# Clearing the tail blocks of the expert output buffer at start-up, and reworking the GpSimd queue's waits ahead of its indirect DMAs

A Trainium2 kernel in raw Bass, reviewed for correctness before it was run.

## The reference

~~~python
import math
import jax
import jax.numpy as jnp
from jax import lax
import numpy as np
D_MODEL = 1024
BATCH = 1
SEQ = 512
DEPTH = 2
GRID_W = 64
CTX_LEN = 256
HG_HEADS = 4
HG_DK = 128
HG_DV = 128
HG_WIDTH = HG_HEADS * HG_DK
HG_VWIDTH = HG_HEADS * HG_DV
F_MIN = 1e-30
RET_HEADS = 4
RET_DK = 128
RET_DV = 256
RET_QK = RET_HEADS * RET_DK
RET_V = RET_HEADS * RET_DV
ROPE_BASE = 10000.0
CHUNK = 64
N_GROUPS = 4
EXPERTS_PER_GROUP = 8
N_EXPERTS = N_GROUPS * EXPERTS_PER_GROUP
TOP_K = 2
D_EXPERT = 256
MOE_BLOCK = 128
N_MOD = 6
EPS = 1e-6
IN_SIZES = (HG_WIDTH, HG_WIDTH, HG_WIDTH, HG_VWIDTH, HG_VWIDTH, RET_QK, RET_QK, RET_V, RET_V, D_MODEL, D_MODEL)
D_IN = sum(IN_SIZES)
IN_SPLITS = tuple(int(s) for s in np.cumsum(IN_SIZES)[:-1])
kernel_name = 'hybrid_hgrn2_retention_hmoe_block'
def rms_norm(a, w):
    a32 = a.astype(jnp.float32)
    out = a32 * lax.rsqrt(jnp.mean(a32 * a32, axis=-1, keepdims=True) + EPS) * w.astype(jnp.float32)
    return out.astype(a.dtype)
def modulate(h, shift, scale):
    return h * (1 + scale) + shift
def heads(a, n_heads):
    b, l, w = a.shape
    return a.reshape(b, l, n_heads, w // n_heads).transpose(0, 2, 1, 3)
def merge_heads(o):
    b, h, l, dh = o.shape
    return o.transpose(0, 2, 1, 3).reshape(b, l, h * dh)
def rope_1d(x, pos):
    d = x.shape[-1]
    inv = ROPE_BASE ** (-jnp.arange(0, d, 2, dtype=jnp.float32) / d)
    ang = pos.astype(jnp.float32)[:, None] * inv
    cos, sin = jnp.cos(ang), jnp.sin(ang)
    x1, x2 = jnp.split(x.astype(jnp.float32), 2, axis=-1)
    return jnp.concatenate([x1 * cos - x2 * sin, x1 * sin + x2 * cos], axis=-1).astype(x.dtype)
def rope_2d(x, row_pos, col_pos):
    xr, xc = jnp.split(x, 2, axis=-1)
    return jnp.concatenate([rope_1d(xr, row_pos), rope_1d(xc, col_pos)], axis=-1)
def chunk_recurrence(q, k, v, log_f, s0):
    b_, h_, t_, _ = q.shape
    dv = v.shape[-1]
    dg = log_f.shape[-1]
    n = t_ // CHUNK
    def blocks(a):
        return jnp.moveaxis(a.astype(jnp.float32).reshape(b_, h_, n, CHUNK, a.shape[-1]), 2, 0)
    mask = jnp.tril(jnp.ones((CHUNK, CHUNK), dtype=bool))[:, :, None]
    def step(s, xs):
        qc, kc, vc, gc = xs
        b = jnp.cumsum(gc, axis=2)
        b_last = b[:, :, -1:, :]
        o_inter = jnp.einsum('bhtd,bhde->bhte', qc * jnp.exp(b), s)
        diff = b[:, :, :, None, :] - b[:, :, None, :, :]
        rel = jnp.where(mask, jnp.exp(jnp.minimum(diff, 0.0)), 0.0)
        if dg == 1:
            scores = jnp.einsum('bhtd,bhsd->bhts', qc, kc) * rel[..., 0]
        else:
            scores = jnp.einsum('bhtd,bhsd,bhtsd->bhts', qc, kc, rel)
        o = o_inter + jnp.einsum('bhts,bhse->bhte', scores, vc)
        s_new = s * jnp.exp(b_last[:, :, 0, :])[..., None] + jnp.einsum('bhsd,bhse->bhde', kc * jnp.exp(b_last - b), vc)
        return s_new, o
    s_fin, o = lax.scan(step, s0, (blocks(q), blocks(k), blocks(v), blocks(log_f)))
    return jnp.moveaxis(o, 0, 2).reshape(b_, h_, t_, dv), s_fin
def flip_seq(a):
    return jnp.flip(a, axis=2)
def two_way(ctx_in, lat_in):
    qc, kfc, kbc, vc, gfc, gbc = ctx_in
    ql, kfl, kbl, vl, gfl, gbl = lat_in
    b_, h_, _, dk = qc.shape
    s0 = jnp.zeros((b_, h_, dk, vc.shape[-1]), jnp.float32)
    oc_f, sc_f = chunk_recurrence(qc, kfc, vc, gfc, s0)
    oc_b, sc_b = chunk_recurrence(flip_seq(qc), flip_seq(kbc), flip_seq(vc), flip_seq(gbc), s0)
    ol_f, _ = chunk_recurrence(ql, kfl, vl, gfl, sc_f)
    ol_b, _ = chunk_recurrence(flip_seq(ql), flip_seq(kbl), flip_seq(vl), flip_seq(gbl), sc_b)
    return oc_f + flip_seq(oc_b), ol_f + flip_seq(ol_b)
def hgrn_lower_bounds(logits):
    p = jax.nn.softmax(logits.astype(jnp.float32), axis=0)
    return jnp.clip(jnp.cumsum(p, axis=0) - p[0], 0.0, 1.0 - 1e-6)
def hgrn_forget(z, lb):
    z = z.astype(jnp.float32)
    sig = jax.nn.sigmoid(z)
    f = lb + (1 - lb) * sig
    log_f = jnp.log(jnp.maximum(f, F_MIN))
    k = (1 - lb) * (1 - sig)
    return heads(k, HG_HEADS), heads(log_f, HG_HEADS)
def token_mixer(h, lc, row_pos, col_pos, w_in, lb_f, lb_b, hg_norm_w, ret_logit, ret_gn_w, w_o_hg, w_o_ret, w_out):
    b_, l_, _ = h.shape
    t_ = l_ - lc
    proj = h @ w_in
    hq, hf_f, hf_b, hi, hg, rq, rk, rv, rg, ga, gb = jnp.split(proj, IN_SPLITS, axis=-1)
    q_hg = heads(jax.nn.silu(hq), HG_HEADS) * (HG_DK ** -0.5)
    i_hg = heads(hi, HG_HEADS)
    k_f, lf_f = hgrn_forget(hf_f, lb_f)
    k_b, lf_b = hgrn_forget(hf_b, lb_b)
    parts = (q_hg, k_f, k_b, i_hg, lf_f, lf_b)
    o_hg_c, o_hg_l = two_way([p[:, :, :lc] for p in parts], [p[:, :, lc:] for p in parts])
    o_hg = jnp.concatenate([o_hg_c, o_hg_l], axis=2)
    o_hg = o_hg * lax.rsqrt(jnp.mean(o_hg * o_hg, axis=-1, keepdims=True) + EPS)
    o_hg = merge_heads(o_hg) * hg_norm_w.astype(jnp.float32) * jax.nn.silu(hg.astype(jnp.float32))
    y_hg = o_hg.astype(h.dtype) @ w_o_hg
    q_r = heads(rq, RET_HEADS) * (RET_DK ** -0.5)
    k_r = heads(rk, RET_HEADS)
    v_r = heads(rv, RET_HEADS)
    q_c, q_l = q_r[:, :, :lc], rope_2d(q_r[:, :, lc:], row_pos, col_pos)
    k_c, k_l = k_r[:, :, :lc], rope_2d(k_r[:, :, lc:], row_pos, col_pos)
    log_gamma = jax.nn.log_sigmoid(ret_logit.astype(jnp.float32))
    def decay(direction, length):
        return jnp.broadcast_to(log_gamma[direction][None, :, None, None], (b_, RET_HEADS, length, 1))
    o_r_c, o_r_l = two_way([q_c, k_c, k_c, v_r[:, :, :lc], decay(0, lc), decay(1, lc)],
                           [q_l, k_l, k_l, v_r[:, :, lc:], decay(0, t_), decay(1, t_)])
    o_r = jnp.concatenate([o_r_c, o_r_l], axis=2)
    mu = jnp.mean(o_r, axis=-1, keepdims=True)
    var = jnp.mean(jnp.square(o_r - mu), axis=-1, keepdims=True)
    o_r = merge_heads((o_r - mu) * lax.rsqrt(var + EPS)) * ret_gn_w.astype(jnp.float32)
    o_r = o_r * jax.nn.silu(rg.astype(jnp.float32))
    y_ret = o_r.astype(h.dtype) @ w_o_ret
    y = (jax.nn.sigmoid(ga) * y_hg + jax.nn.sigmoid(gb) * y_ret) @ w_out
    return y[:, :lc], y[:, lc:]
def hierarchical_moe(h, wg, bg, we, be, w_gate, w_up, w_down):
    n_tok, d = h.shape
    h32 = h.astype(jnp.float32)
    g_logits = h32 @ wg.astype(jnp.float32) + bg.astype(jnp.float32)
    g_prob = jax.nn.softmax(g_logits, axis=-1)
    grp = jnp.argmax(g_logits, axis=-1)
    g_val = jnp.take_along_axis(g_prob, grp[:, None], axis=1)
    e_logits = (h32 @ we.astype(jnp.float32) + be.astype(jnp.float32)).reshape(n_tok, N_GROUPS, EXPERTS_PER_GROUP)
    e_in_grp = jnp.take_along_axis(e_logits, grp[:, None, None], axis=1)[:, 0]
    top_val, top_idx = lax.top_k(e_in_grp, TOP_K)
    weights = g_val * jax.nn.softmax(top_val, axis=-1)
    expert = grp[:, None] * EXPERTS_PER_GROUP + top_idx
    n_assign = n_tok * TOP_K
    flat_e = expert.reshape(-1)
    flat_tok = jnp.repeat(jnp.arange(n_tok), TOP_K)
    flat_w = weights.reshape(-1)
    order = jnp.argsort(flat_e)
    e_sorted = flat_e[order]
    tok_sorted = flat_tok[order]
    counts = jnp.bincount(flat_e, length=N_EXPERTS)
    padded = ((counts + MOE_BLOCK - 1) // MOE_BLOCK) * MOE_BLOCK
    seg_start = jnp.cumsum(counts) - counts
    pad_end = jnp.cumsum(padded)
    pad_start = pad_end - padded
    dest = pad_start[e_sorted] + (jnp.arange(n_assign) - seg_start[e_sorted])
    n_blocks = (n_assign + N_EXPERTS * (MOE_BLOCK - 1) + MOE_BLOCK - 1) // MOE_BLOCK
    buf_tok = jnp.full((n_blocks * MOE_BLOCK,), n_tok, jnp.int32).at[dest].set(tok_sorted.astype(jnp.int32))
    block_expert = jnp.minimum(jnp.searchsorted(pad_end, jnp.arange(n_blocks) * MOE_BLOCK, side='right'), N_EXPERTS - 1)
    h_pad = jnp.concatenate([h, jnp.zeros((1, d), h.dtype)], axis=0)
    x_blocks = h_pad[buf_tok].reshape(n_blocks, MOE_BLOCK, d)
    def expert_block(args):
        xb, e = args
        return (jax.nn.silu(xb @ w_gate[e]) * (xb @ w_up[e])) @ w_down[e]
    y_buf = lax.map(expert_block, (x_blocks, block_expert)).reshape(n_blocks * MOE_BLOCK, d)
    y_assign = y_buf[dest] * flat_w[order][:, None].astype(h.dtype)
    return jax.ops.segment_sum(y_assign, tok_sorted, num_segments=n_tok)
def setup_inputs(seed: int = 0) -> dict:
    key = jax.random.key(seed)
    ks = jax.random.split(key, 26)
    f32 = jnp.float32
    d = D_MODEL
    def nrm(k, shape, scale):
        return jax.random.normal(k, shape, f32) * scale
    base_decay_logit = jnp.asarray(np.log(2.0 ** (5 + np.arange(RET_HEADS)) - 1.0), f32)
    return {
        'x': nrm(ks[0], (BATCH, SEQ, d), 1.0),
        'c': nrm(ks[1], (BATCH, d), 1.0),
        'ctx': nrm(ks[2], (BATCH, CTX_LEN, d), 1.0),
        'c_ctx': nrm(ks[3], (d,), 1.0),
        'w_mod': nrm(ks[4], (DEPTH, d, N_MOD * d), 0.5 * d ** -0.5),
        'b_mod': nrm(ks[5], (DEPTH, N_MOD * d), 0.02),
        'norm_mix_w': 1.0 + nrm(ks[6], (DEPTH, d), 0.05),
        'norm_ffn_w': 1.0 + nrm(ks[7], (DEPTH, d), 0.05),
        'w_in': nrm(ks[8], (DEPTH, d, D_IN), d ** -0.5),
        'hgrn_lb_logits': nrm(ks[9], (2, DEPTH, HG_WIDTH), 1.0),
        'hgrn_norm_w': 1.0 + nrm(ks[10], (DEPTH, HG_VWIDTH), 0.05),
        'ret_decay_logit': base_decay_logit + nrm(ks[11], (DEPTH, 2, RET_HEADS), 0.1),
        'ret_gn_w': 1.0 + nrm(ks[12], (DEPTH, RET_V), 0.05),
        'w_o_hgrn': nrm(ks[13], (DEPTH, HG_VWIDTH, d), HG_VWIDTH ** -0.5),
        'w_o_ret': nrm(ks[14], (DEPTH, RET_V, d), RET_V ** -0.5),
        'w_out': nrm(ks[15], (DEPTH, d, d), d ** -0.5),
        'router_group_w': nrm(ks[16], (DEPTH, d, N_GROUPS), d ** -0.5),
        'router_group_b': nrm(ks[17], (DEPTH, N_GROUPS), 0.01),
        'router_expert_w': nrm(ks[18], (DEPTH, d, N_EXPERTS), d ** -0.5),
        'router_expert_b': nrm(ks[19], (DEPTH, N_EXPERTS), 0.01),
        'expert_w_gate': nrm(ks[20], (DEPTH, N_EXPERTS, d, D_EXPERT), d ** -0.5),
        'expert_w_up': nrm(ks[21], (DEPTH, N_EXPERTS, d, D_EXPERT), d ** -0.5),
        'expert_w_down': nrm(ks[22], (DEPTH, N_EXPERTS, D_EXPERT, d), D_EXPERT ** -0.5),
        'final_norm_w': 1.0 + nrm(ks[23], (d,), 0.05),
    }
def reference(x, c, ctx, c_ctx, w_mod, b_mod, norm_mix_w, norm_ffn_w, w_in, hgrn_lb_logits, hgrn_norm_w,
              ret_decay_logit, ret_gn_w, w_o_hgrn, w_o_ret, w_out, router_group_w, router_group_b,
              router_expert_w, router_expert_b, expert_w_gate, expert_w_up, expert_w_down, final_norm_w):
    b_, t_, d = x.shape
    lc = ctx.shape[1]
    ROWS = t_ // GRID_W
    row_pos = jnp.repeat(jnp.arange(ROWS), GRID_W)
    col_pos = jnp.tile(jnp.arange(GRID_W), ROWS)
    lb_fwd = hgrn_lower_bounds(hgrn_lb_logits[0])
    lb_bwd = hgrn_lower_bounds(hgrn_lb_logits[1])
    silu_c = jax.nn.silu(c)
    silu_cc = jax.nn.silu(c_ctx)
    for layer in range(DEPTH):
        mod_x = (silu_c @ w_mod[layer] + b_mod[layer])[:, None, :]
        mod_c = (silu_cc @ w_mod[layer] + b_mod[layer])[None, None, :]
        sh1x, sc1x, g1x, sh2x, sc2x, g2x = jnp.split(mod_x, N_MOD, axis=-1)
        sh1c, sc1c, g1c, sh2c, sc2c, g2c = jnp.split(mod_c, N_MOD, axis=-1)
        h = jnp.concatenate([modulate(rms_norm(ctx, norm_mix_w[layer]), sh1c, sc1c),
                             modulate(rms_norm(x, norm_mix_w[layer]), sh1x, sc1x)], axis=1)
        y_c, y_x = token_mixer(h, lc, row_pos, col_pos, w_in[layer], lb_fwd[layer], lb_bwd[layer],
                               hgrn_norm_w[layer], ret_decay_logit[layer], ret_gn_w[layer],
                               w_o_hgrn[layer], w_o_ret[layer], w_out[layer])
        x = x + g1x * y_x
        moe_args = (router_group_w[layer], router_group_b[layer], router_expert_w[layer], router_expert_b[layer],
                    expert_w_gate[layer], expert_w_up[layer], expert_w_down[layer])
        h_x = modulate(rms_norm(x, norm_ffn_w[layer]), sh2x, sc2x)
        if layer < DEPTH - 1:
            ctx = ctx + g1c * y_c
            h_c = modulate(rms_norm(ctx, norm_ffn_w[layer]), sh2c, sc2c)
            tokens = jnp.concatenate([h_c, h_x], axis=1).reshape(-1, d)
            y = hierarchical_moe(tokens, *moe_args).reshape(b_, lc + t_, d)
            ctx = ctx + g2c * y[:, :lc]
            x = x + g2x * y[:, lc:]
        else:
            y = hierarchical_moe(h_x.reshape(-1, d), *moe_args).reshape(b_, t_, d)
            x = x + g2x * y
    return rms_norm(x, final_norm_w)
_drawn_inputs = setup_inputs
def setup_inputs(seed=0):
    import zlib
    import numpy as np
    out = dict(_drawn_inputs(seed))
    spreads = {}
    factors = {'hgrn_lb_logits': 6.256,
     'hgrn_norm_w': 4.887,
     'ret_gn_w': 4.771,
     'router_group_b': 45.223,
     'router_expert_b': 22.775,
     'norm_ffn_w': 2.721}
    for name, (base, spread) in spreads.items():
        noise = np.random.default_rng([zlib.crc32(name.encode()), seed]).standard_normal(out[name].shape)
        drawn = base * np.exp(spread * noise) if base else spread * noise
        out[name] = jnp.asarray(drawn.astype(out[name].dtype))
    for name, factor in factors.items():
        out[name] = (out[name] * factor).astype(out[name].dtype)
    return out
~~~

## The kernel before

This version passed the check below.

Parts that the change does not touch are left out, as marked.

~~~python
from contextlib import ExitStack
import concourse.bass as bass
from concourse import mybir
F32 = mybir.dt.float32
BF16 = mybir.dt.bfloat16
I32 = mybir.dt.int32
U32 = mybir.dt.uint32
ALU = mybir.AluOpType
ACT = mybir.ActivationFunctionType
AX = mybir.AxisListType
P = 128
D = 1024
KD = D // P
LAT, CTX = 512, 256
TOK = CTX + LAT
TT = TOK // P
DEPTH = 2
SEG = ((0, CTX, 1), (CTX, TOK, 0))
HEADS = 4
DV = 256
C = 64
LEVELS = 6
PART = 256
NPART = TOK // PART
UNITS = HEADS * 2 * NPART
EPS = 1e-6
F_MIN = 1e-30
QSCALE = float(P) ** -0.5
NG, NPG = 4, 8
NE = NG * NPG
DE = 256
BLK = 128
TOPK = 2
NBMAX = NE + TOPK * TOK // BLK
NBMAX += NBMAX % 2
CAP = NBMAX * BLK
XW = TOK + P
GROUPS = [("ff", 512, 0), ("fb", 1024, 0), ("q", 0, 0), ("v", 1536, 1), ("g", 2048, 0),
          ("rq", 2560, 0), ("rk", 3072, 0), ("rv0", 3584, 1), ("rv1", 4096, 1), ("rg0", 4608, 0), ("rg1", 5120, 0),
          ("ga0", 5632, 0), ("ga1", 6144, 0), ("gb0", 6656, 0), ("gb1", 7168, 0)]
NHG = 5
TILES = [(g, m) for g, (_, _, tm) in enumerate(GROUPS) for m in range(TT // 2 if tm else 4)]
TILES_HG = sum(1 for g, _ in TILES if g < NHG)
STEPS = len(TILES) - TILES_HG
SCR = {"rq": 0, "rk": 4, "rg0": 8, "rg1": 12, "ga0": 16, "ga1": 20, "gb0": 24, "gb1": 28}
UNIT_AT = {u * STEPS // UNITS: u for u in range(UNITS)}
NMOD = 6 * D // 512
USES = NMOD + len(GROUPS) + 4
V_BMOD, V_MIX, V_FFN, V_HGN, V_GN, V_FIN, V_RB, V_LB, V_N = 0, 48, 56, 64, 68, 76, 84, 85, 101
PER_LAYER = {}
# ... lines 51 to 67 left out
def build(nc, a):
    with ExitStack() as ctx:
        def sb(name, shape, dt=F32):
            return ctx.enter_context(nc.sbuf_tensor(name, shape, dt))
        sems = {}
        def sem(name):
            if name not in sems:
                sems[name] = ctx.enter_context(nc.semaphore(name))
            return sems[name]
        def after(name, L, n):
            return sem(name), L * PER_LAYER.get(name, 0) + n
        xT = sb("xT", [P, KD, TOK])
        hT = sb("hT", [P, KD, TOK])
        ring = sb("ring", [P, 2, KD, 512])
        cst = sb("cst", [P, 2 * P + 2 * 7 * C])
        ident, meanw = cst[:, 0:P], cst[:, P:2 * P]
        masks = [cst[:, 2 * P + i * 7 * C:2 * P + (i + 1) * 7 * C].rearrange("p (l t) -> p l t", l=7) for i in range(2)]
        eps = sb("eps", [P, 1])
        ccrow = sb("ccrow", [16, P])
        cT = sb("cT", [P, 16])
        vrow = sb("vrow", [V_N, P])
        vec = sb("vec", [P, V_N])
        modT = sb("modT", [P, 48, 2])
        amod = sb("amod", [P, 2, KD, 2])
        lbm = sb("lbm", [P, 4, 8])
        dec = sb("dec", [P, 6, 8])
        wrt = sb("wrt", [P, KD, NG + NE])
        AR = 29000
        arena = sb("arena", [P, AR])
        def ar(off, n, **kw):
            assert off + n <= AR
# ... lines 99 to 103 left out
        hq = ar(0, 3072, a=4)
        sig = [ar(3072, 3072, a=4), ar(6144, 3072, a=4)]
        hv = ar(9216, 3072, a=TT)
        hgate = ar(12288, 3072, a=4)
        E = ar(15360, 8 * PART, a=8)
        QL = ar(17408, 7 * PART, a=7)
        KL = ar(19200, 7 * PART, a=7)
        Pc = ar(20992, 4 * (C + 1), a=4)
        ff = ar(21252, PART)
        kk = ar(21508, PART)
        gg = ar(21764, 4 * (C + 1), a=4)
        keep = ar(22024, 4 * (C + 1), a=4)
        msk = ar(22284, 7 * C, a=7)
        scT = ar(22732, C)
        kTs = ar(22796, P)
        S = ar(22924, 3 * P, a=3)
        oacc = ar(23308, TT * P, a=TT)
        stage = [ar(24076, 1024), ar(25100, 1024)]
        junk = ar(26124, P)
        ss = ar(26252, 16)
        rgate = ar(15360, 6144, a=8)
        rqk = [ar(0, 1536, a=2), ar(1536, 1536, a=2)]
        rv = [ar(3072, 1536, a=TT), ar(4608, 1536, a=TT)]
        rtmp = ar(6144, LAT)
        PT = ar(6656, 3584)
        Wd = ar(10240, XW)
        Dc = ar(11136, XW)
        rc = ar(21504, 2 * LAT + P + 3 * XW)
        cosT, sinT, perm = rc[:, 0:512], rc[:, 512:1024], rc[:, 1024:1152]
        XX, XP, XN = [rc[:, 1152 + i * XW:1152 + (i + 1) * XW] for i in range(3)]
        on = ar(25344, 512, a=2)
        wtmp = ar(25856, XW)
        dtmp = ar(26752, XW)
        rst = ar(27648, 64)
        merged = ar(0, 6144, a=8)
        gab = [ar(6144, 1536, a=2), ar(7680, 1536, a=2)]
        ytmp = ar(9216, TOK)
        WE = [ar(i * 6144, 6144) for i in range(2)]
        XB = [ar(12288 + i * 1024, 1024) for i in range(2)]
        XT = [ar(14336 + i * 1024, 1024, a=8) for i in range(2)]
        sg = [ar(16384 + i * 256, 256) for i in range(2)]
        hid = [ar(16896 + i * 256, 256) for i in range(2)]
        hidT = [ar(17408 + i * 256, 256, a=2) for i in range(2)]
        YB = [ar(17920 + i * 1024, 1024) for i in range(2)]
        mc = ar(20000, P + NBMAX * NE + NE + NBMAX)
        tri, jm = mc[:, 0:P], mc[:, P:P + NBMAX * NE].rearrange("p (j e) -> p j e", e=NE)
        io = mc[:, P + NBMAX * NE:P + NBMAX * NE + NE]
        lgT = ar(21700, TOK)
        Lg = ar(22470, TT * 36, a=TT)
        ro = ar(22700, 2300)
        hstg = [ar(25000, 1024), ar(26024, 1024)]
        trib = sb("trib", [P, 2 * P], BF16)
        Mb = sb("Mb", [P, TT, NE], BF16)
        u8 = sb("u8", [P, 2 * TT, 8], U32)
        slots = sb("slots", [P, 4, TT], U32)
        tokid = sb("tokid", [P, TT], I32)
        idx0 = sb("idx0", [P, NBMAX], I32)
        idxs = sb("idxs", [P, NBMAX], I32)
        idxc = sb("idxc", [P, 2], I32)
        ebi = sb("ebi", [1, NBMAX + 2], I32)
        ps = ctx.enter_context(nc.psum_tensor("ps", [P, 8, 512], F32))
        def pair(b):
            return ps[:, b:b + 2, :].rearrange("p b n -> p (b n)")
        def tokens(b):
            return pair(b)[:, 256:1024]
        def dram(name, shape, dt=F32):
            return nc.dram_tensor(name, shape, dt, kind="Internal").ap()
        scr = dram("scr", (32, P, TOK))
        scrv = dram("scrv", (TOK, 1024))
        hrow = dram("hrow", (TOK, D))
        yrow = dram("yrow", (CAP, D))
        idxd = [dram(f"idxd{i}", (CAP, 1), I32) for i in range(DEPTH)]
        def uses(L):
            out = [a["w_mod"][L][:, g * 512:(g + 1) * 512] for g in range(NMOD)]
            out += [a["w_in"][L][:, c:c + 512] for _, c, _ in GROUPS]
            out += [a[n][L][:, c:c + 512] for n in ("w_o_ret", "w_out") for c in (0, 512)]
            return [x.rearrange("(k p) n -> p k n", p=P) for x in out]
        def used(L, n):
            if n < NMOD:
                return after("mod_mm", L, n + 1)
            n -= NMOD
            if n < len(GROUPS):
                return after("proj_mm", L, 1 + max(i for i, (g, _) in enumerate(TILES) if g == n))
            n -= len(GROUPS)
            return after("y_mm", L, 4 * (n + 1)) if n < 2 else after("out_mm", L, 4 * (n - 1))
        stream = [(L, n, x) for L in range(DEPTH) for n, x in enumerate(uses(L))]
        def ring_ready(eng, L, n):
            i = L * USES + n
            eng.wait_ge(sem(f"ring{i % 2}"), 16 * (i // 2 + 1))
        def reg_wait(eng, s, v, least=1):
            eng.wait_ge(s, v)
            if not isinstance(v, int):
                eng.wait_ge(s, least)
        def ret_transposes(pe, L, i):
            pe.wait_ge(*after("ro_ev", L, i + 1))
            if i >= 2:
                pe.wait_ge(*after("rg_done", L, i - 1))
            for e in range(2):
                mm = pe.transpose(ps[:, 6 + i % 2, e * P:(e + 1) * P], on[:, i % 2, e * P:(e + 1) * P], ident)
            mm.then_inc(sem("roT_mm"), 1)
        def head_gate(dve, L, h):
            dve.wait_ge(*after("oT_mm", L, h + 1))
            dve.scalar_tensor_tensor(out=hgate[:, h, :], in0=pair(6)[:, 0:TOK], scalar=vec[:, V_HGN + h:V_HGN + h + 1],
# ... lines 207 to 217 left out
        def _(sp):
# ... lines 219 to 231 left out
            for L in range(DEPTH):
# ... lines 233 to 250 left out
                for k, (g, m) in enumerate(TILES):
                    i = k - TILES_HG
                    if i >= 0:
                        sp.wait_ge(*after("proj_ev", L, k + 1))
                        name, _, tm = GROUPS[g]
                        if tm:
                            c0 = 512 if name == "rv1" else 0
                            dst = scrv[2 * m * P:(2 * m + 2) * P, c0:c0 + 512].rearrange("(b p) n -> p b n", p=P)
                            src = stage[i % 2].rearrange("p (b n) -> p b n", b=2)
                        else:
                            dst, src = scr[SCR[name] + m], stage[i % 2][:, 0:TOK]
                        sp.dma_start(dst, src).then_inc(sem(f"spill{i % 2}"), 16)
                    if k + 1 == len(TILES) or TILES[k + 1][0] != g:
# ... lines 264 to 298 left out
                sp.wait_ge(*after("plan", L, 1))
                npairs = sp.value_load(ebi[0:1, NBMAX:NBMAX + 1], min_val=NE // 2, max_val=NBMAX // 2)
                last = sp.value_load(ebi[0:1, NBMAX + 1:NBMAX + 2], min_val=NE - 2, max_val=NBMAX - 2)
                def weights(i, b, which):
                    e = sp.value_load(ebi[0:1, bass.ds(2 * i + b, 1)], min_val=0, max_val=NE - 1)
# ... lines 304 to 314 left out
                def stores(i, b, j):
                    reg_wait(sp, sem(f"yev_a{L}"), 2 * i + b + 1)
                    reg_wait(sp, sem(f"yev_v{L}"), 2 * i + b + 1)
                    dst = yrow[bass.ds(j * BLK, BLK), :]
                    sp.dma_start(dst, YB[b]).then_inc(sem(f"yst{b}_{L}"), 16)
                for b in range(2):
                    weights(0, b, 0)
                    weights(0, b, 1)
                with sp.Fori(1, npairs) as i:
                    for b in range(2):
                        weights(i, b, 0)
# ... lines 326 to 328 left out
                for b in range(2):
                    sp.wait_ge(sem(f"yev_a{L}"), last + b + 1)
                    sp.wait_ge(sem(f"yev_v{L}"), last + b + 1)
                    sp.dma_start(yrow[bass.ds((last + b) * BLK, BLK), :], YB[b]).then_inc(sem(f"yst{b}_{L}"), 16)
            for t in range(LAT // P):
                sp.wait_ge(sem("o_ev"), t + 1)
# ... lines 335 to 338 left out
        def _(pe):
# ... lines 340 to 359 left out
            for L in range(DEPTH):
# ... lines 361 to 534 left out
                pe.wait_ge(*after("hstg", L, TT))
                npairs = pe.value_load(ebi[0:1, NBMAX:NBMAX + 1], min_val=NE // 2, max_val=NBMAX // 2)
                def blocks(i):
                    first = isinstance(i, int)
                    for b in range(2):
                        j = 2 * i + b
                        reg_wait(pe, sem(f"xg{b}_{L}"), 16 * i + 16, 16)
                        if not first or b:
                            reg_wait(pe, sem(f"xt_a{L}"), j)
                            reg_wait(pe, sem(f"xt_v{L}"), j)
                        for k in range(KD):
                            mm = pe.transpose(pair(0)[:, k * P:(k + 1) * P], XB[b][:, k:D:KD], ident)
                        mm.then_inc(sem(f"xt_mm{L}"), 1)
                    for b in range(2):
                        j = 2 * i + b
                        reg_wait(pe, sem(f"wgu{b}_{L}"), 32 * i + 32, 32)
                        reg_wait(pe, sem(f"xt_a{L}"), j + 1)
                        reg_wait(pe, sem(f"xt_v{L}"), j + 1)
                        for k in range(KD):
                            mm = pe.matmul(ps[:, 2 + b, :], XT[b][:, k, :], WE[b][:, k * 512:(k + 1) * 512], start=k == 0,
                                           stop=k == KD - 1)
                        mm.then_inc(sem(f"g_mm{L}"), 1)
                    for b in range(2):
                        j = 2 * i + b
                        reg_wait(pe, sem(f"hid{L}"), j + 1)
                        for k in range(2):
                            mm = pe.transpose(ps[:, 4, k * P:(k + 1) * P], hid[b][:, k:DE:2], ident)
                        mm.then_inc(sem(f"ht_mm{L}"), 1)
                        reg_wait(pe, sem(f"hidT{L}"), j + 1)
                        reg_wait(pe, sem(f"wd{b}_{L}"), 16 * i + 16, 16)
                        if not first or b:
                            reg_wait(pe, sem(f"yev_a{L}"), j)
                            reg_wait(pe, sem(f"yev_v{L}"), j)
                        for n in range(2):
                            for k in range(2):
# ... lines 570 to 573 left out
                blocks(0)
                with pe.Fori(1, npairs) as i:
                    blocks(i)
                for t in range(TT):
# ... lines 578 to 594 left out
        def _(act):
# ... lines 596 to 602 left out
                    act.activation(hT[:, m, :], xT[:, m, :], ACT.Square).then_inc(sem(f"sq{tag}"), 1)
            def norm_rstd(tag, L):
                act.wait_ge(*after(f"ms{tag}", L, 1))
                link(act.activation(rstd, tokens(0), ACT.Ln, bias=eps[:]))
                act.activation(rstd, rstd, ACT.Exp, scale=-0.5).then_inc(sem(f"rstd{tag}"), 1)
            def norm_shift(tag, L, shift, T=SEG):
                n = 0
                for m in range(KD):
                    for s0, s1, s in T:
                        n += 1
                        act.wait_ge(*after(f"hm{tag}", L, n))
                        act.activation(hT[:, m, s0:s1], hT[:, m, s0:s1], ACT.Identity,
                                       bias=modT[:, shift * 8 + m, s:s + 1]).then_inc(sem(f"h{tag}"), 1)
            act.wait_ge(sem("init"), 1)
            act.wait_ge(sem("cc_mm"), 1)
            act.activation(cT[:], ps[:, 7, 0:16], ACT.Silu).then_inc(sem("cT"), 1)
            act.wait_ge(sem("cT"), 1)
            act.activation(eps[:], eps[:], ACT.Copy).then_inc(sem("cT"), 1)
            for L in range(DEPTH):
                for g in range(NMOD):
                    act.wait_ge(*after("mod_mm", L, g + 1))
                    act.activation(mrow[0:2, g * 512:(g + 1) * 512], ps[0:2, 4 + g % 2, :], ACT.Copy).then_inc(sem("mod_ev"), 1)
                act.wait_ge(*after("pre", L, 3))
                act.activation(lbm[:, 0, :], lbm[:, 0, :], ACT.Exp).then_inc(sem("pre_a"), 1)
                act.activation(lbm[:, 1, :], lbm[:, 1, :], ACT.Exp).then_inc(sem("pre_a"), 1)
                link(act.activation(dec[:, 1, :], dec[:, 1, :], ACT.Exp, scale=-1.0))
                act.activation(dec[:, 1, :], dec[:, 1, :], ACT.Ln, bias=1.0).then_inc(sem("pre_a"), 1)
                act.wait_ge(sem("x_cp"), KD)
                if L:
                    act.wait_ge(*after("x_end", L - 1, KD * TT))
                norm_squares("_mix", L)
                norm_rstd("_mix", L)
                act.wait_ge(*after("amod", L, 1))
                norm_shift("_mix", L, 0)
                def unit_log(u):
                    act.wait_ge(*after("f", L, u + 1))
                    act.activation(gg[:, :, 1:C + 1], ff.rearrange("p (c t) -> p c t", t=C), ACT.Ln).then_inc(sem("lnf"), 1)
                def unit_exp(u):
                    act.wait_ge(*after("dd", L, u + 1))
                    act.activation(E, E, ACT.Exp).then_inc(sem("ee"), 1)
                def head_norm(h):
                    act.wait_ge(*after("o_evh", L, 12 * (h + 1)))
                    for t in range(TT):
                        link(act.activation(junk, oacc[:, t, :], ACT.Square, accum_out=ss[:, t:t + 1]))
                    link(act.activation(ss[:, 8:8 + TT], ss[:, 0:TT], ACT.Ln, scale=1.0 / P, bias=eps[:]))
                    act.activation(ss[:, 8:8 + TT], ss[:, 8:8 + TT], ACT.Exp, scale=-0.5).then_inc(sem("hr"), 1)
                for k, (g, m) in enumerate(TILES):
                    name, _, tm = GROUPS[g]
                    b = 2 * (k % 2)
                    st = k - TILES_HG
                    if st == 0:
                        unit_log(0)
                        unit_exp(0)
                    act.wait_ge(*after("proj_mm", L, k + 1))
                    src = tokens(b)
                    if name in ("ff", "fb"):
                        ins = act.activation(sig[name == "fb"][:, m, :], src, ACT.Sigmoid)
                    elif name == "q":
                        ins = act.activation(hq[:, m, :], src, ACT.Silu)
                    elif name == "g":
                        ins = act.activation(hgate[:, m, :], src, ACT.Silu)
                    elif name == "v":
                        ins = act.activation(hv[:, 2 * m:2 * m + 2, :], ps[:, b:b + 2, :], ACT.Copy)
                    else:
                        if st >= 2:
                            act.wait_ge(*after(f"spill{st % 2}", L, 16 * (st // 2)))
                        fn = {"rg": ACT.Silu, "ga": ACT.Sigmoid, "gb": ACT.Sigmoid}.get(name[:2], ACT.Copy)
                        if tm:
                            ins = act.activation(stage[st % 2], pair(b), fn)
                        else:
                            ins = act.activation(stage[st % 2][:, 0:TOK], src, fn, scale=QSCALE if name == "rq" else 1.0)
                    ins.then_inc(sem("proj_ev"), 1)
                    if st in UNIT_AT:
                        u = UNIT_AT[st]
                        if u + 1 < UNITS:
                            unit_log(u + 1)
                            unit_exp(u + 1)
                        if u % 6 == 5:
                            head_norm(u // 6)
                act.wait_ge(*after("rc_ld", L, 32))
                act.wait_ge(*after("hgate", L, HEADS))
                for h in range(HEADS):
                    lf, lb = dec[:, 3, h:h + 1], dec[:, 3, 4 + h:5 + h]
                    if h:
                        act.wait_ge(*after("rsc_ev", L, 8 * h))
                    act.activation(Wd, XP, ACT.Exp, scale=lf).then_inc(sem("dt"), 1)
                    act.activation(wtmp, XN, ACT.Exp, scale=lb).then_inc(sem("dt"), 1)
                    act.activation(Dc, XX, ACT.Exp, scale=lf, bias=dec[:, 4, h:h + 1]).then_inc(sem("dt"), 1)
                    act.activation(dtmp, XX, ACT.Exp, scale=dec[:, 5, 4 + h:5 + h], bias=dec[:, 4, 4 + h:5 + h]).then_inc(sem("dt"), 1)
                    for t in range(TT):
                        i = TT * h + t
                        act.wait_ge(*after("rvar", L, i + 1))
                        r = rst[:, 32 + 4 * (i % 2):33 + 4 * (i % 2)]
                        link(act.activation(r, rst[:, 17 + 4 * (i % 2):18 + 4 * (i % 2)], ACT.Ln, bias=eps[:]))
                        act.activation(r, r, ACT.Exp, scale=-0.5).then_inc(sem("rr"), 1)
                act.wait_ge(*after("x_mid", L, 2 * KD))
                norm_squares("_ffn", L)
                norm_rstd("_ffn", L)
                norm_shift("_ffn", L, 3)
                act.wait_ge(*after("lg_mm", L, 1))
                act.activation(lgT[0:36, :], tokens(2)[0:36, :], ACT.Identity, bias=vec[0:36, V_RB:V_RB + 1]).then_inc(sem("lgT"), 1)
                for t in range(TT):
                    act.wait_ge(*after("hrow_mm", L, t + 1))
# ... lines 706 to 711 left out
                act.wait_ge(*after("plan", L, 1))
                npairs = act.value_load(ebi[0:1, NBMAX:NBMAX + 1], min_val=NE // 2, max_val=NBMAX // 2)
                def blocks(i):
                    first = isinstance(i, int)
                    for b in range(2):
                        j = 2 * i + b
                        if not first:
                            reg_wait(act, sem(f"g_mm{L}"), j - 1)
                        reg_wait(act, sem(f"xt_mm{L}"), j + 1)
                        act.activation(XT[b][:, 0:4, :], ps[:, 0, :].rearrange("p (k t) -> p k t", k=4), ACT.Copy).then_inc(sem(f"xt_a{L}"), 1)
                    for b in range(2):
                        j = 2 * i + b
                        if not first:
                            reg_wait(act, sem(f"hid{L}"), j - 1)
                        reg_wait(act, sem(f"g_mm{L}"), j + 1)
                        act.activation(sg[b], ps[:, 2 + b, 0:DE], ACT.Silu).then_inc(sem(f"sg{L}"), 1)
                    for b in range(2):
                        j = 2 * i + b
                        if not first:
                            reg_wait(act, sem(f"yst{b}_{L}"), 16 * i, 16)
                        reg_wait(act, sem(f"d_mm{L}"), j + 1)
                        act.activation(YB[b][:, 0:512], ps[:, 5, :], ACT.Copy).then_inc(sem(f"yev_a{L}"), 1)
                blocks(0)
                with act.Fori(1, npairs) as i:
                    blocks(i)
            act.wait_ge(*after("x_end", DEPTH - 1, KD * TT))
# ... lines 738 to 745 left out
        def _(dve):
# ... lines 747 to 764 left out
            for L in range(DEPTH):
# ... lines 766 to 971 left out
                sl = r_(1410, 4 * TT, a=4)
                ebf = r_(1440, NBMAX + 2)
                link(dve.memset(pad, -3.0e38))
                link(dve.tensor_copy(pad[:, :, 0:NG], Lg[:, :, 0:NG]))
# ... lines 976 to 1019 left out
                for n in range(1, TT):
                    link(dve.tensor_scalar(bs, cnt, float(n * BLK), None, ALU.is_gt))
                    link(dve.tensor_tensor(nb, nb, bs, ALU.add))
                link(dve.tensor_tensor_scan(inc, one32, nb, 0.0, ALU.mult, ALU.add))
                link(dve.tensor_tensor(bs, inc, nb, ALU.subtract))
                for c0 in range(0, NBMAX, NBMAX // 2):
                    n2 = NBMAX // 2
                    jt = r_(1500, n2 * NE, a=n2)
                    link(dve.tensor_tensor(jt, jm[:, c0:c0 + n2, :], inc.unsqueeze(1).to_broadcast([P, n2, NE]), ALU.is_ge))
                    link(dve.tensor_reduce(ebf[:, c0:c0 + n2], jt, AX.X, ALU.add))
                link(dve.tensor_scalar(ebf[:, 0:NBMAX], ebf[:, 0:NBMAX], float(NE - 1), None, ALU.min))
                hb = mc[:, P + NBMAX * NE + NE:P + NBMAX * NE + NE + NBMAX]
                link(dve.tensor_tensor(hb, hb, inc[:, NE - 1:NE].to_broadcast([P, NBMAX]), ALU.is_lt))
                link(dve.tensor_reduce(ebf[:, NBMAX:NBMAX + 1], hb[:, 0:NBMAX:2], AX.X, ALU.add))
                link(dve.tensor_scalar(ebf[:, NBMAX + 1:NBMAX + 2], ebf[:, NBMAX:NBMAX + 1], 2.0, -2.0, ALU.mult, ALU.add))
                dve.tensor_copy(ebi[0:1, :], ebf[0:1, :]).then_inc(sem("plan"), 1)
                for i, O in enumerate((O1, O2)):
                    for dst, tab in ((rk, rank), (bb, bs.unsqueeze(1).to_broadcast([P, TT, NE]))):
                        t4 = tmp4.rearrange("p (a b) -> p a b", a=TT)
                        link(dve.tensor_tensor(t4, O, tab, ALU.mult))
                        link(dve.tensor_reduce(dst[:, i, :], t4, AX.X, ALU.add))
                link(dve.tensor_scalar(rj, rk, float(BLK), None, ALU.is_ge))
                for n in range(2, TT):
                    link(dve.tensor_scalar(t6, rk, float(n * BLK), None, ALU.is_ge))
                    link(dve.tensor_tensor(rj, rj, t6, ALU.add))
                link(dve.tensor_tensor(bb, bb, rj, ALU.add))
                link(dve.tensor_scalar(rj, rj, float(-BLK), None, ALU.mult))
                link(dve.tensor_tensor(rk, rk, rj, ALU.add))
                link(dve.tensor_scalar(t6, bb, float(BLK), None, ALU.mult))
                link(dve.tensor_tensor(sl[:, 0:2, :], t6, rk, ALU.add))
                link(dve.tensor_scalar(t6, rk, float(NBMAX), None, ALU.mult))
                link(dve.tensor_tensor(sl[:, 2:4, :], t6, bb, ALU.add))
                dve.tensor_copy(slots[:], sl).then_inc(sem("slots"), 1)
                npairs = dve.value_load(ebi[0:1, NBMAX:NBMAX + 1], min_val=NE // 2, max_val=NBMAX // 2)
                def blocks(i):
                    first = isinstance(i, int)
                    for b in range(2):
                        j = 2 * i + b
                        if not first:
                            reg_wait(dve, sem(f"g_mm{L}"), j - 1)
                        reg_wait(dve, sem(f"xt_mm{L}"), j + 1)
                        dve.tensor_copy(XT[b][:, 4:8, :], ps[:, 1, :].rearrange("p (k t) -> p k t", k=4)).then_inc(sem(f"xt_v{L}"), 1)
                    for b in range(2):
                        j = 2 * i + b
                        reg_wait(dve, sem(f"sg{L}"), j + 1)
                        if not first:
                            reg_wait(dve, sem(f"ht_mm{L}"), j - 1)
                        dve.tensor_tensor(hid[b], ps[:, 2 + b, DE:2 * DE], sg[b], ALU.mult).then_inc(sem(f"hid{L}"), 1)
                    for b in range(2):
                        j = 2 * i + b
                        reg_wait(dve, sem(f"ht_mm{L}"), j + 1)
                        dve.tensor_copy(hidT[b], ps[:, 4, 0:256].rearrange("p (k t) -> p k t", k=2)).then_inc(sem(f"hidT{L}"), 1)
                        if not first:
                            reg_wait(dve, sem(f"yst{b}_{L}"), 16 * i, 16)
                        reg_wait(dve, sem(f"d_mm{L}"), j + 1)
                        dve.tensor_copy(YB[b][:, 512:1024], ps[:, 6, :]).then_inc(sem(f"yev_v{L}"), 1)
                blocks(0)
                with dve.Fori(1, npairs) as i:
                    blocks(i)
                for t in range(TT):
                    s = 1 if t < CTX // P else 0
                    dve.wait_ge(*after(f"yg{t % 2}", L, 32 * (t // 2 + 1)))
                    if t >= 2:
                        dve.wait_ge(*after("yc_mm", L, t - 1))
                    y = WE[t % 2]
                    dve.tensor_scalar(XB[t % 2], y[:, 0:D], w12[:, 0, t:t + 1], None, ALU.mult).then_inc(sem("yc"), 1)
                    dve.wait_ge(*after("yc", L, 2 * t + 1))
                    dve.scalar_tensor_tensor(out=XB[t % 2], in0=y[:, D:2 * D], scalar=w12[:, 1, t:t + 1], in1=XB[t % 2],
                                             op0=ALU.mult, op1=ALU.add).then_inc(sem("yc"), 1)
                    dve.wait_ge(*after("yc_mm", L, t + 1))
                    for m in range(KD):
                        x = xT[:, m, t * P:(t + 1) * P]
                        dve.scalar_tensor_tensor(out=x, in0=pair(2 * (t % 2))[:, m * P:(m + 1) * P], scalar=modT[:, 40 + m, s:s + 1],
                                                 in1=x, op0=ALU.mult, op1=ALU.add).then_inc(sem("x_end"), 1)
                dve.wait_ge(*after("x_end", L, KD * TT))
                dve.memset(gg[:, 0, 0:1], 0.0).then_inc(sem("final_vec"), 1)
                dve.wait_ge(*after("final_vec", L, 1))
            dve.wait_ge(sem("rstd_fin"), 1)
            for m in range(KD):
                for s0, s1, s in SEG:
                    dve.scalar_tensor_tensor(out=hT[:, m, s0:s1], in0=xT[:, m, s0:s1], scalar=vec[:, V_FIN + m:V_FIN + m + 1],
                                             in1=rstd[:, s0:s1], op0=ALU.mult, op1=ALU.mult).then_inc(sem("h_fin"), 1)
        @block.gpsimd
        def _(pool):
            pool.iota(tokid[:], pattern=[[P, TT]], base=0, channel_multiplier=1).then_inc(sem("tokid"), 1)
            for L in range(DEPTH):
                pool.memset(idx0[:], 0).then_inc(sem("idx0"), 1)
                for u in range(UNITS):
                    h, d, n, part = unit(u)
                    pool.wait_ge(*after("ee", L, u + 1))
                    pool.wait_ge(*after("k", L, u + 1))
                    if u:
                        pool.wait_ge(*after("o_mmh", L, 2 * u))
                    pool.tensor_tensor(KL, E[:, 1 - d:8 - d, :], kk.unsqueeze(1).to_broadcast([P, 7, PART]),
                                       ALU.mult).then_inc(sem("kl"), 1)
                pool.wait_ge(*after("slots", L, 1))
                pool.wait_ge(*after("idx_clr", L, 16))
                pool.wait_ge(sem("tokid"), 1)
                for t in range(TT):
                    for i in range(2):
                        pool.indirect_dma_start(
                            out=idxd[L], out_offset=bass.IndirectOffsetOnAxis(ap=slots[:, 2 + i, t:t + 1], axis=0),
                            in_=tokid[:, t:t + 1], in_offset=None).then_inc(sem("idx_sc"), 16)
                pool.wait_ge(*after("idxs", L, 16))
                for i in range(2):
                    pool.wait_ge(*after(f"hrow{i}", L, 16 * (TT // 2)))
                npairs = pool.value_load(ebi[0:1, NBMAX:NBMAX + 1], min_val=NE // 2, max_val=NBMAX // 2)
                def blocks(i):
                    for b in range(2):
                        j = 2 * i + b
                        if not isinstance(i, int):
                            reg_wait(pool, sem(f"xt_mm{L}"), j - 1)
                        pool.tensor_copy(idxc[:, b:b + 1], idxs[:, bass.ds(j, 1)]).then_inc(sem(f"idxc{L}"), 1)
                        reg_wait(pool, sem(f"idxc{L}"), j + 1)
                        pool.indirect_dma_start(
                            out=XB[b], out_offset=None, in_=hrow,
                            in_offset=bass.IndirectOffsetOnAxis(ap=idxc[:, b:b + 1].bitcast(U32), axis=0)).then_inc(sem(f"xg{b}_{L}"), 16)
                blocks(0)
                with pool.Fori(1, npairs) as i:
                    blocks(i)
                for b in range(2):
                    reg_wait(pool, sem(f"yst{b}_{L}"), 16 * npairs, 16)
                for t in range(TT):
                    if t >= 2:
                        pool.wait_ge(*after("yc", L, 2 * (t - 1)))
                    for i in range(2):
                        pool.indirect_dma_start(
                            out=WE[t % 2][:, i * D:(i + 1) * D], out_offset=None, in_=yrow,
                            in_offset=bass.IndirectOffsetOnAxis(ap=slots[:, i, t:t + 1], axis=0)).then_inc(sem(f"yg{t % 2}"), 16)
def HEADS_S(u, n):
    scan, part = divmod(u, NPART)
    return 13 * scan + 1 + 4 * part + n
SCORES = [(s, CTX, TOK) for s in range(0, TOK, P)] + [(s, 0, CTX) for s in range(0, CTX, P)]
PT_AT = [sum(q1 - q0 for _, q0, q1 in SCORES[:n]) for n in range(len(SCORES))]
_INS = ["x", "c", "ctx", "c_ctx", "w_mod", "b_mod", "norm_mix_w", "norm_ffn_w", "w_in", "hgrn_lb_logits", "hgrn_norm_w",
        "ret_decay_logit", "ret_gn_w", "w_o_hgrn", "w_o_ret", "w_out", "router_group_w", "router_group_b",
        "router_expert_w", "router_expert_b", "expert_w_gate", "expert_w_up", "expert_w_down", "final_norm_w"]
def tables():
    import numpy as np
    f = np.float32
    cst = np.zeros((P, 2 * P + 2 * 7 * C), f)
    cst[:, 0:P] = np.eye(P)
    cst[:, P:2 * P] = 1.0 / D
    s, t = np.meshgrid(np.arange(C), np.arange(C), indexing="ij")
    for d in range(2):
        m = np.zeros((C, 7, C), f)
        for l in range(LEVELS):
            w = C >> l
            same = s // w == t // w
            first, second = (s, t) if d == 0 else (t, s)
            m[:, l, :] = same & (first % w < w // 2) & (second % w >= w // 2)
        m[:, 6, :] = np.eye(C) * QSCALE
        cst[:, 2 * P + d * 7 * C:2 * P + (d + 1) * 7 * C] = np.tile(m.reshape(C, -1), (2, 1))
    rc = np.zeros((P, 2 * LAT + P + 3 * XW), f)
    pos = np.arange(LAT)
    inv = (10000.0 ** (-np.arange(0, 64, 2, dtype=f) / f(64))).astype(f)
    for half, x in enumerate((pos // 64, pos % 64)):
        ang = (inv[:, None] * x[None, :].astype(f)).astype(f)
        for i, sign in ((0, -1.0), (1, 1.0)):
            r = slice(64 * half + 32 * i, 64 * half + 32 * (i + 1))
            rc[r, 0:512] = np.cos(ang)
            rc[r, 512:1024] = sign * np.sin(ang)
    for i in range(P):
        rc[i ^ 32, 1024 + i] = 1.0
    xx = np.arange(XW)[None, :] - 384 - np.arange(P)[:, None]
    rc[:, 1152:1152 + XW] = xx
    rc[:, 1152 + XW:1152 + 2 * XW] = np.maximum(xx, 0)
    rc[:, 1152 + 2 * XW:] = np.maximum(-xx, 0)
    mc = np.zeros((P, P + NBMAX * NE + NE + NBMAX), f)
    mc[:, 0:P] = np.triu(np.ones((P, P)), 1)
    mc[:, P:P + NBMAX * NE] = np.repeat(np.arange(NBMAX), NE)[None, :]
    mc[:, P + NBMAX * NE:P + NBMAX * NE + NE] = np.arange(NE)[None, :]
    mc[:, P + NBMAX * NE + NE:] = np.arange(NBMAX)[None, :]
    return {"cst": cst, "rc": rc, "mc": mc}
def kernel(**inputs):
# ... lines 1195 to 1202 left out
    for name, x in data.items():
        arrays[f"in_{name}"] = x
        aps[name] = nc.dram_tensor(f"in_{name}", x.shape, _mybir.dt.from_np(x.dtype), kind="ExternalInput").ap()
    aps["out"] = nc.dram_tensor("out_0", (1, LAT, D), _mybir.dt.float32, kind="ExternalOutput").ap()
# ... lines 1207 to 1210 left out
~~~

## The change

The routed expert loop always fills at least 32 of the 44 blocks of `yrow`. The change therefore has GpSimd write zeros to the other twelve at start-up, using `stage[0]` as the zero source, and ScalarE waits for those stores before it first uses `stage[0]`. On the GpSimd queue, the waits on `idxc` and `yst` that precede indirect DMAs become a wait followed by a tiny add on a scratch tile `nil`, so that an engine instruction stands between the wait and the DMA. The numeric result should not change.

~~~diff
--- before.py
+++ after.py
@@ -151,8 +151,9 @@
         lgT = ar(21700, TOK)
         Lg = ar(22470, TT * 36, a=TT)
         ro = ar(22700, 2300)
         hstg = [ar(25000, 1024), ar(26024, 1024)]
+        nil = sb("nil", [P, 4])
         trib = sb("trib", [P, 2 * P], BF16)
         Mb = sb("Mb", [P, TT, NE], BF16)
         u8 = sb("u8", [P, 2 * TT, 8], U32)
         slots = sb("slots", [P, 4, TT], U32)
@@ -650,8 +651,10 @@
                     name, _, tm = GROUPS[g]
                     b = 2 * (k % 2)
                     st = k - TILES_HG
                     if st == 0:
+                        if L == 0:
+                            act.wait_ge(sem("yclr"), 16 * (NBMAX - NE))
                         unit_log(0)
                         unit_exp(0)
                     act.wait_ge(*after("proj_mm", L, k + 1))
                     src = tokens(b)
@@ -1100,8 +1103,16 @@
                     dve.scalar_tensor_tensor(out=hT[:, m, s0:s1], in0=xT[:, m, s0:s1], scalar=vec[:, V_FIN + m:V_FIN + m + 1],
                                              in1=rstd[:, s0:s1], op0=ALU.mult, op1=ALU.mult).then_inc(sem("h_fin"), 1)
         @block.gpsimd
         def _(pool):
+            def after_wait(s, v, c=1):
+                pool.wait_ge(s, v)
+                pool.tensor_tensor(nil[:, c:c + 1], nil[:, 0:1], nil[:, 0:1], ALU.add)
+            pool.memset(nil[:], 0.0).then_inc(sem("clr"), 1)
+            pool.memset(stage[0], 0.0).then_inc(sem("clr"), 1)
+            pool.wait_ge(sem("clr"), 2)
+            for j in range(NE, NBMAX):
+                pool.dma_start(yrow[j * BLK:(j + 1) * BLK, :], stage[0]).then_inc(sem("yclr"), 16)
             pool.iota(tokid[:], pattern=[[P, TT]], base=0, channel_multiplier=1).then_inc(sem("tokid"), 1)
             for L in range(DEPTH):
                 pool.memset(idx0[:], 0).then_inc(sem("idx0"), 1)
                 for u in range(UNITS):
@@ -1129,17 +1140,17 @@
                         j = 2 * i + b
                         if not isinstance(i, int):
                             reg_wait(pool, sem(f"xt_mm{L}"), j - 1)
                         pool.tensor_copy(idxc[:, b:b + 1], idxs[:, bass.ds(j, 1)]).then_inc(sem(f"idxc{L}"), 1)
-                        reg_wait(pool, sem(f"idxc{L}"), j + 1)
+                        after_wait(sem(f"idxc{L}"), j + 1)
                         pool.indirect_dma_start(
                             out=XB[b], out_offset=None, in_=hrow,
                             in_offset=bass.IndirectOffsetOnAxis(ap=idxc[:, b:b + 1].bitcast(U32), axis=0)).then_inc(sem(f"xg{b}_{L}"), 16)
                 blocks(0)
                 with pool.Fori(1, npairs) as i:
                     blocks(i)
                 for b in range(2):
-                    reg_wait(pool, sem(f"yst{b}_{L}"), 16 * npairs, 16)
+                    after_wait(sem(f"yst{b}_{L}"), 16 * npairs, 2 + b)
                 for t in range(TT):
                     if t >= 2:
                         pool.wait_ge(*after("yc", L, 2 * (t - 1)))
                     for i in range(2):
~~~

## The check

The check is the build for the chip, then a run in the instruction-level simulator with its race detector on. The run must end, and the outputs must be finite and agree with the reference within bounds. The ways it can end:

A. it passes
B. a data race: two accesses to the same memory (SBUF, PSUM or DRAM) that nothing orders, a PSUM bank conflict among them
C. a semaphore race: a wait that different increments can meet, or an increment or clear that is not ordered with a wait and can change what the wait sees
D. deadlock or hang: instructions wait on each other for ever, whether the build finds the cycle, the simulator stops, or the run times out
E. NaN or inf turns up in an output or on the way
F. wrong values: finite, but they differ from the reference by more than the check allows
G. a read of memory that was never written or still holds another tile's data, or an access out of bounds
H. the build refuses the kernel: no space, an operand or instruction that the hardware rules do not allow, or a check of the builder such as low-precision accumulation
I. the chip stops the program with an error

## The review, before the run

**`stage[0]` as zero source.** This deserves the least trust, because the buffer is a slice of the shared arena, words 24076 to 25100.
- Pool writes it with `pool.memset(stage[0], 0.0).then_inc(sem("clr"), 1)`. The twelve DMAs read it after `pool.wait_ge(sem("clr"), 2)`; two memsets give exactly 2.
- The next visible writer is ScalarE at `st == 0`. It first waits for `16 * (NBMAX - NE)`. NBMAX is 32 + 12 = 44, so this is 192, and twelve DMAs of 16 give 192. A wait for the full total cannot be met by a partial mix of completions.
- The overlapping views `rc` (21504–25344), `ro` (22700–25000) and `hstg[0]` (25000–26024) belong to later phases, downstream of that wait.
- What remains is whatever runs before the projections in layer 0. `rstd` and `mrow` are defined in omitted lines, as is the staging for x. If one of them covers words 24076–25100, the start-up memset races with it. The visible hgrn views place `oacc` up to 24076 and `stage[1]` from 25100, so none of those overlaps. This suspicion is not fully closed.

**`yrow`.** Pool clears rows of blocks 32 to 43, and SP later stores expert blocks there.
- SP waits on `yev_a{L}` from ScalarE, which has already passed the `yclr` wait, so each store follows the clear.
- The final gathers follow `yst`, which follows those stores.
- The clearing DMAs touch disjoint rows, and [128, 1024] fp32 matches on both sides.

**Dropped static wait.** `reg_wait` issued a register wait and then a static `least` wait, and the Pool sites now have only the first.
- The register value already implies `least`, so the count is not weakened: `j + 1` for `idxc`, `16 * npairs` for `yst`.
- The passing version already trusts bare register waits before a DMA: `sp.wait_ge(sem(f"yev_v{L}"), last + b + 1)` directly precedes the `YB[b]` store. The detector therefore honours register waits there.
- A register wait directly before a compute instruction has no precedent in the visible code, so a little risk stays with the build and the detector.

**`nil`.** The memset is awaited through `clr`, so column 0 is written before it is read, and it is never written again.
- Column 1 is rewritten every block and the add carries no increment.
- Between two such writes stands `pool.tensor_copy(idxc...)` with its increment, and the next add waits for that. With in-order completion on the engine, the earlier add is finished. PE code already relies on this rule when only its last `mm` increments.
- The two `yst` waits use columns 2 and 3, so the back-to-back adds do not collide. Layer 1 reuses them only after many awaited Pool instructions.
- Each lane reads and writes its own partition, so no GpSimd core reads another core's output.

**`idxc` and `XB`.** The index copy still increments `idxc{L}`, and the indirect DMA still follows the wait for `j + 1`. The slot-reuse wait on `xt_mm{L}` at `j - 1` is unchanged.

**Deadlock.** Pool's new work comes first in its stream and waits only on its own memsets. ScalarE's `yclr` wait therefore always completes, and no cycle arises.

**Space.** The visible SBUF tensors total about 208,000 bytes per partition. The Trainium skill's SBUF page leaves about 208 KiB (212,992 bytes) usable, so 16 more bytes fit. Two more semaphores stay below the 256 on the core, of which some are reserved.

**Numerics and legality.** The added values are zeros that no output uses. The `pool.tensor_tensor` form matches the existing `KL` call. GpSimd touches no PSUM here.

Chances: A 70%, B 14%, C 4%, D 2%, E 1%, F 2%, G 2%, H 4%, I 1%.
Forecast: A.

## The result

The version passed the check.

## An earlier try

An earlier version of this change failed with a data race:

~~~text
RaceCondition: Single-core race (core 0)
WRITE(nil) without proper synchronization with prior op WRITE(nil) which is Pool instruction #152, but this WRITE is only synchronized with Pool instructions through #151.
Prior Instruction I-14354 :  PL TensorTensor wait:S[idxc0]>=R[Pool_tmp_14351] out=[dt.float32@nil_set+1:[[2, 128], [1, 1]]] in=[dt.float32@nil_set:[[2, 128], [1, 1]], dt.float32@nil_set:[[2, 128], [1, 1]]] op=AluOpType.add 
Current Instruction I-14363 :  PL TensorTensor wait:S[yst0_0]>=R[Pool_tmp_14360] out=[dt.float32@nil_set+1:[[2, 128], [1, 1]]] in=[dt.float32@nil_set:[[2, 128], [1, 1]], dt.float32@nil_set:[[2, 128], [1, 1]]] op=AluOpType.add 
~~~

From that version to this one:

~~~diff
--- before.py
+++ after.py
@@ -146,19 +146,19 @@
         hidT = [ar(17408 + i * 256, 256, a=2) for i in range(2)]
         YB = [ar(17920 + i * 1024, 1024) for i in range(2)]
         mc = ar(20000, P + NBMAX * NE + NE + NBMAX)
         tri, jm = mc[:, 0:P], mc[:, P:P + NBMAX * NE].rearrange("p (j e) -> p j e", e=NE)
         io = mc[:, P + NBMAX * NE:P + NBMAX * NE + NE]
         lgT = ar(21700, TOK)
         Lg = ar(22470, TT * 36, a=TT)
         ro = ar(22700, 2300)
         hstg = [ar(25000, 1024), ar(26024, 1024)]
-        nil = sb("nil", [P, 2])
+        nil = sb("nil", [P, 4])
         trib = sb("trib", [P, 2 * P], BF16)
         Mb = sb("Mb", [P, TT, NE], BF16)
         u8 = sb("u8", [P, 2 * TT, 8], U32)
         slots = sb("slots", [P, 4, TT], U32)
         tokid = sb("tokid", [P, TT], I32)
         idx0 = sb("idx0", [P, NBMAX], I32)
         idxs = sb("idxs", [P, NBMAX], I32)
         idxc = sb("idxc", [P, 2], I32)
         ebi = sb("ebi", [1, NBMAX + 2], I32)
@@ -1098,21 +1098,21 @@
                 dve.memset(gg[:, 0, 0:1], 0.0).then_inc(sem("final_vec"), 1)
                 dve.wait_ge(*after("final_vec", L, 1))
             dve.wait_ge(sem("rstd_fin"), 1)
             for m in range(KD):
                 for s0, s1, s in SEG:
                     dve.scalar_tensor_tensor(out=hT[:, m, s0:s1], in0=xT[:, m, s0:s1], scalar=vec[:, V_FIN + m:V_FIN + m + 1],
                                              in1=rstd[:, s0:s1], op0=ALU.mult, op1=ALU.mult).then_inc(sem("h_fin"), 1)
         @block.gpsimd
         def _(pool):
-            def after_wait(s, v):
+            def after_wait(s, v, c=1):
                 pool.wait_ge(s, v)
-                pool.tensor_tensor(nil[:, 1:2], nil[:, 0:1], nil[:, 0:1], ALU.add)
+                pool.tensor_tensor(nil[:, c:c + 1], nil[:, 0:1], nil[:, 0:1], ALU.add)
             pool.memset(nil[:], 0.0).then_inc(sem("clr"), 1)
             pool.memset(stage[0], 0.0).then_inc(sem("clr"), 1)
             pool.wait_ge(sem("clr"), 2)
             for j in range(NE, NBMAX):
                 pool.dma_start(yrow[j * BLK:(j + 1) * BLK, :], stage[0]).then_inc(sem("yclr"), 16)
             pool.iota(tokid[:], pattern=[[P, TT]], base=0, channel_multiplier=1).then_inc(sem("tokid"), 1)
             for L in range(DEPTH):
                 pool.memset(idx0[:], 0).then_inc(sem("idx0"), 1)
                 for u in range(UNITS):
@@ -1143,19 +1143,19 @@
                         pool.tensor_copy(idxc[:, b:b + 1], idxs[:, bass.ds(j, 1)]).then_inc(sem(f"idxc{L}"), 1)
                         after_wait(sem(f"idxc{L}"), j + 1)
                         pool.indirect_dma_start(
                             out=XB[b], out_offset=None, in_=hrow,
                             in_offset=bass.IndirectOffsetOnAxis(ap=idxc[:, b:b + 1].bitcast(U32), axis=0)).then_inc(sem(f"xg{b}_{L}"), 16)
                 blocks(0)
                 with pool.Fori(1, npairs) as i:
                     blocks(i)
                 for b in range(2):
-                    after_wait(sem(f"yst{b}_{L}"), 16 * npairs)
+                    after_wait(sem(f"yst{b}_{L}"), 16 * npairs, 2 + b)
                 for t in range(TT):
                     if t >= 2:
                         pool.wait_ge(*after("yc", L, 2 * (t - 1)))
                     for i in range(2):
                         pool.indirect_dma_start(
                             out=WE[t % 2][:, i * D:(i + 1) * D], out_offset=None, in_=yrow,
                             in_offset=bass.IndirectOffsetOnAxis(ap=slots[:, i, t:t + 1], axis=0)).then_inc(sem(f"yg{t % 2}"), 16)
 def HEADS_S(u, n):
     scan, part = divmod(u, NPART)
~~~

## Which parts matter

Each of these was run through the same check:

- the change without its part at lines 1133 to 1133 (from `reg_wait(pool, sem(f"idxc{L}"), j + 1)`) of the kernel before: passed the check
- the change without its part at lines 1141 to 1141 (from `reg_wait(pool, sem(f"yst{b}_{L}"), 16 * npairs, 16)`) of the kernel before: passed the check

## Why

**The scratch tile `nil`.** The earlier try settles this place. There every add wrote column 1, and the detector stopped on the pair below.

- The prior write is an add with `wait:S[idxc0]>=R[Pool_tmp_14351]`. A register operand means it belongs to the `Fori` body, since `blocks(0)` waits on constants.
- The current write is the add with `wait:S[yst0_0]>=R[Pool_tmp_14360]`. It was "only synchronized with Pool instructions through #151", and the prior add was #152.

An add in `after_wait` has no increment, so it takes a wait on a later Pool compute instruction, or an explicit drain, to prove it finished. Inside the block loop there is one. `pool.tensor_copy(idxc[:, b:b + 1], ...)` stands between two adds and increments `idxc{L}`, and the next add waits for `j + 1`, which covers the previous add too.

After the `b = 1` add of the last trip, no Pool compute instruction follows before the first `yst` add. #151 fits the index copy whose increment that add had waited for.

The `yst` wait gives no help, although its chain runs through a gather issued after the add. PE waits for both `xg{b}_{L}` before it multiplies, and the stores come later. Issuing a DMA behind the add is evidently not credited as completion of the add.

The present version passes `2 + b`, so the two `yst` adds write columns 2 and 3 while the loop keeps column 1. One shared column for both `yst` adds would meet the same rule, since nothing counted stands between them (not run). Layer 1 writes column 1 again behind a wait for the first `idxc1` increment, and columns 2 and 3 after Pool has waited on many of them. Column 0 is only read, and its memset is covered by `pool.wait_ge(sem("clr"), 2)`.

**The waits replaced by `after_wait`.** Each of the two sites was put back to `reg_wait` in its own run, and both runs passed. The kernel before had `reg_wait` at both and passed. So neither replacement is needed for this check. The static `least` wait that `reg_wait` adds is not needed either: `j + 1` and `16 * npairs` already exceed it.

**`stage[0]` as the zero source.** Twelve DMAs of 16 give 192, and ScalarE waits for `16 * (NBMAX - NE)` = 16 × (44 − 32) = 192. It does so in layer 0 before the first `rq` tile overwrites `stage[0]`. A smaller count could be met by parts of several DMAs while one was still reading, and with no wait nothing shown would order ScalarE's overwrite of the source after the DMAs' reads (neither run). The two memsets are both counted in `clr` before the first DMA reads.

**`yrow`.** Blocks 32 to 43 are cleared and may later be stored by SP. SP's stores wait on `yev_a{L}`, which ScalarE increments after passing the `yclr` wait. The final gathers come after the `yst{b}_{L}` waits in Pool's stream, so they follow both.

**What stays open.** No run leaves out the clear, the ScalarE wait or the memset of `stage[0]` alone. The kernel before passed without any clear, so the zeros are not needed for this check. Omitted lines define `rstd`, `mrow` and the input staging; the pass shows that the detector found no conflict with the early memset, but the printed code does not show why.

## On a chip

The pass is a simulator run; no chip run is shown. The tool text puts the register wait on the `TensorTensor` itself, so on a chip the following indirect DMA relies on Pool not issuing it ahead of that waiting add. Nothing shown measures this for the pair used here.

## The review in hindsight

The forecast A was right. The deciding step was the one on `nil`: "Between two such writes stands `pool.tensor_copy(idxc...)` with its increment, and the next add waits for that." That is the ordering the detector accepts inside the loop, and the review then checked that the `yst` adds use other columns.

One pair is not named. The review justified columns 2 and 3 with "so the back-to-back adds do not collide", meaning the two `yst` adds against each other. The pair that failed in the earlier try is another one: the last `idxc` add of the loop against the first `yst` add, with no counted Pool compute instruction between them. Columns 2 and 3 close that pair as well, so the conclusion stood, but the boundary between loop and tail was not spelled out.

The doubt about a register wait directly before a compute instruction can be dropped. The tool text of the earlier try shows such a wait carried by the `TensorTensor`, and the order through #151 fits the detector crediting it; the present version has the same kind of waits and passed. The review placed the least trust in `stage[0]` because it is a slice of the shared arena, and left the omitted lines as an open suspicion; the early memset proved harmless in this check.

## What to carry to other kernels

When a change adds helper instructions that write scratch memory, list every consecutive pair of writes to the same bytes, including the last one of a loop against the first one after it. For each pair, name a semaphore increment on the first write or on the completion of a later compute instruction of the same engine (not a nop, and not a DMA issued behind it), and the wait for that count before the second write, or, for two writes of one engine, an explicit drain between them. In the earlier try program order on Pool was not enough for the detector, and neither was a wait whose chain ran only through a DMA issued after the first write. If neither exists, give the write its own bytes, or its own increment with a wait on it before the second write.
